# A change to a kernel

A Trainium2 kernel in Tile. Each change is traced through the code before it is run; then its result is given, and at the end why.

## The inputs

From the reference program:

~~~python
D_MODEL = 1024
BATCH = 1
SEQ = 512
DEPTH = 2
GRID_W = 64
CTX_LEN = 256
N_EVEN = (DEPTH + 1) // 2
N_ODD = DEPTH // 2
EPS = 1e-6
ROPE_THETA = 10000.0
Q_BLOCK = 128
ADA_CHUNKS = 6
SSD_HEADS = 16
SSD_HEADDIM = 64
SSD_INNER = SSD_HEADS * SSD_HEADDIM
SSD_GROUPS = 4
SSD_STATE = 128
SSD_CONV = 3
SSD_CHUNK = 128
SSD_CONV_DIM = SSD_INNER + 2 * SSD_GROUPS * SSD_STATE
SSD_COLS = SSD_INNER + SSD_CONV_DIM + 2 * SSD_HEADS
ATT_HEADS = 16
ATT_KV_HEADS = 4
ATT_HEADDIM = 64
ATT_Q = ATT_HEADS * ATT_HEADDIM
ATT_KV = ATT_KV_HEADS * ATT_HEADDIM
ATT_COLS = ATT_Q + 2 * ATT_KV
AB_IN = SSD_COLS + ATT_COLS
AB_OUT = SSD_INNER + ATT_Q
MLA_HEADS = 16
MLA_NOPE = 64
MLA_ROPE = 32
MLA_V = 64
MLA_Q_RANK = 384
MLA_KV_RANK = 256
MLA_IN = MLA_Q_RANK + MLA_KV_RANK + MLA_ROPE
FFN_HIDDEN = -(-(8 * D_MODEL) // (3 * 256)) * 256
kernel_name = 'hybrid_ssd_gqa_mla_prefix_dit'
~~~

The reference program's inputs, by name, type and shape:

~~~text
x: float32 [1, 512, 1024]
c: float32 [1, 1024]
ctx: float32 [1, 256, 1024]
c_ctx: float32 [1024]
ada_w: float32 [2, 1024, 6144]
ada_b: float32 [2, 6144]
norm1_g: float32 [2, 1024]
norm2_g: float32 [2, 1024]
ffn_w_up: float32 [2, 1024, 5632]
ffn_w_down: float32 [2, 2816, 1024]
ab_w_in: float32 [1, 1024, 4640]
ab_w_out: float32 [1, 2048, 1024]
ssd_conv_w: float32 [1, 3, 2048]
ssd_conv_b: float32 [1, 2048]
ssd_a_log: float32 [1, 2, 16]
ssd_dt_bias: float32 [1, 2, 16]
ssd_d: float32 [1, 16]
ssd_norm_g: float32 [1, 1024]
att_q_g: float32 [1, 64]
att_k_g: float32 [1, 64]
mla_w_in: float32 [1, 1024, 672]
mla_q_norm_g: float32 [1, 384]
mla_w_uq: float32 [1, 384, 1536]
mla_kv_norm_g: float32 [1, 256]
mla_w_ukv: float32 [1, 256, 2048]
mla_w_o: float32 [1, 1024, 1024]
final_norm_g: float32 [1024]
~~~

## The kernel

This version passes the check below. Parts that the changes do not touch are left out, as marked.

~~~python
from contextlib import ExitStack
from itertools import islice
import numpy as np
import concourse.bass as bass
import concourse.tile as tile
from concourse import mybir
from concourse._compat import with_exitstack
F32 = mybir.dt.float32
F32R = mybir.dt.float32r
AF = mybir.ActivationFunctionType
ALU = mybir.AluOpType
AX = mybir.AxisListType
PSUM = bass.MemoryType.PSUM
DRAM = bass.MemoryType.DRAM
P = 128
D = 1024
KD = 8
NL = 4
NT = 6
TL = NL * P
TA = NT * P
HID = 2816
EPS = 1e-6
TP = 772
XBC0 = 1024
DT0 = 3072
Q0 = 3104
K0 = 4128
ADA_RATIO = 0.25
ADA_DVE = 0.14
Y_RATIO = 0.07
MLA_DELAY = 0
WO_AHEAD = 2
SPLIT_AHEAD = 4
WA0 = 8
G1 = "b2"
G2 = "mm"
WRAW0 = 1
WHL0 = 1
NORM_DELAY = 0
SSD_STEPS = "s0 l00 s1 l01 s2 l10 s3 l11 s4 y0 l20 s5 l21 y1 l30 l31 y2 y3".split()
SSD_ORDER = ((4, 5, 0, 1, 2, 3), (5, 4, 3, 2, 1, 0))
FFN_PARTS = ((0, 1), (2, 3, 4), (5, 6, 7), (8, 9, 10))
MLA_SCALE = 96.0 ** -0.5
def r32(ap):
    return ap.bitcast(F32)
def tcol(t):
    o = t * P + (t >= NL)
    return slice(o, o + P)
def drive(main, side=None, ratio=1.0, rest=True):
    acc = 0.0
    for _ in main:
        if side is None:
            continue
        acc += ratio
        while acc >= 1.0:
            acc -= 1.0
            if next(side, "end") == "end":
                side = None
                break
    if side is not None and rest:
        for _ in side:
            pass
def chain(*gens):
    for g in gens:
        yield from g
class Halves:
    def __init__(self, src):
        self.src, self.shape = src.rearrange("p k (h s e) -> p k h s e", s=2, e=64), src.shape
    def load(self, nc, t):
        d = t.rearrange("p k (s h e) -> p k s h e", s=2, e=64)
        for k in range(self.shape[1]):
            for s in range(2):
                nc.sync.dma_start(d[:, k, s], self.src[:, k, :, s])
class WStream:
    def __init__(self, k, name):
        self.k, self.name = k, name
        self.plan = []
        self.raw, self.hl = {}, {}
        self.nd = self.ns = 0
        self.nraw, self.nhl = 2, 4
        self.live = 0
        self.pat = "P"
        self.stop = 1 << 30
    def add(self, srcs):
        i = len(self.plan)
        self.plan.extend(srcs)
        return list(range(i, len(self.plan)))
    def dma(self):
        src = self.plan[self.nd]
        t = self.k.f([P] + list(src.shape[1:]), F32, "wr")
        if isinstance(src, Halves):
            src.load(self.k.nc, t)
        else:
            self.k.nc.sync.dma_start(t, src)
        self.raw[self.nd] = t
        self.nd += 1
    def split(self):
# ... lines 99 to 102 left out
        raw = self.raw.pop(i)
# ... lines 104 to 107 left out
        eng.tensor_tensor(lo, raw, r32(hi), op=ALU.subtract)
        self.hl[i] = (hi, lo)
        self.live += 1
        self.ns += 1
    def lim(self, nraw, nhl):
        self.nraw, self.nhl = nraw, nhl
        self.pump()
    def pump(self):
        while True:
            go = False
            while self.nd < min(len(self.plan), self.stop + self.nraw) and len(self.raw) < self.nraw:
                self.dma()
                go = True
            if self.ns < self.nd and self.live < self.nhl and self.ns < self.stop:
                self.split()
                go = True
            if not go:
                return
    def get(self, i):
        while self.ns <= i:
            self.split()
        return self.hl[i]
    def free(self, i):
        if i in self.hl:
            del self.hl[i]
            self.live -= 1
        self.pump()
class Kern:
    def __init__(self, ctx, tc, a, out, dbg=None):
        self.ctx, self.tc, self.nc, self.a, self.out = ctx, tc, tc.nc, a, out
        self.dbg = dbg or {}
        self.n = 0
        self.cp = ctx.enter_context(tc.tile_pool(name="cp", bufs=1))
        self.smp = ctx.enter_context(tc.tile_pool(name="smp", bufs=3))
        self.fp = ctx.enter_context(tc.tile_pool(name="fp", bufs=14))
        self.sp = ctx.enter_context(tc.tile_pool(name="sp", bufs=33))
        self.dp = ctx.enter_context(tc.tile_pool(name="dp", bufs=1, space=DRAM))
        self.pp = None
        self.ep = None
    def nm(self, s):
        self.n += 1
        return f"{s}{self.n}"
    def f(self, shape, dt=F32, name="f"):
        return self.fp.tile(shape, dt, tag="f", name=self.nm(name))
    def s(self, shape, dt=F32, name="s"):
        return self.sp.tile(shape, dt, tag="s", name=self.nm(name))
    def e(self, shape, dt=F32, name="e"):
        return self.ep.tile(shape, dt, tag="e", name=self.nm(name))
    def small(self, n, name="m"):
        return self.smp.tile([P, n], F32, tag=name, bufs=3, name=self.nm(name))
    def med(self, n, name):
        tag = self.mtags.get(name, name)
        return self.mp.tile([P, n], F32, tag=tag, bufs=self.mbufs[tag], name=self.nm(name))
    def meds(self, tags, **bufs):
        self.mtags, self.mbufs = tags, bufs
        return self.tc.tile_pool(name=self.nm("mp"), bufs=1)
    def c(self, shape, dt=F32, name="c"):
        return self.cp.tile(shape, dt, name=self.nm(name))
    def ps(self, name, shape):
        tag = self.ptags.get(name, name)
        if tag == "b2":
            t = self.pA.tile([P, 2, 512], F32, tag=tag, bufs=2, name=self.nm(name))
            return t if shape == [P, 2, 512] else t[:, 0, 0:shape[1]]
        return self.pp.tile(shape, F32, tag=tag, bufs=self.pbufs[tag], name=self.nm(name))
    def psum(self, tags, **bufs):
        self.ptags, self.pbufs = tags, bufs
        return self.tc.tile_pool(name=self.nm("pp"), bufs=1, space=PSUM)
    def dump(self, name, *pairs):
        if name in self.dbg:
            for dst, src in pairs:
                self.nc.sync.dma_start(dst(self.dbg[name]), src)
    def tr(self, out, in_, n=P):
        self.nc.tensor.transpose(out, in_, self.ident[:n, :n])
    def tr_r(self, out, in_, n=P):
        self.nc.tensor.transpose(out.bitcast(F32R), in_, self.identr[:n, :n])
    def rstd(self, ss, n, cols, name="rs"):
        nc = self.nc
        m = self.small(cols, name + "m")
        nc.vector.tensor_scalar(m, ss, 1.0 / n, EPS, op0=ALU.mult, op1=ALU.add)
        r = self.small(cols, name)
        nc.gpsimd.tensor_tensor(r, m, self.mhalf[:, 0:cols], op=ALU.pow)
        return r
    def piece(self, w, kt0, nk, c0, ncols):
        return w[kt0 * P:(kt0 + nk) * P, c0:c0 + ncols].rearrange("(k p) f -> p k f", p=P)
    def block_pieces(self, w, kt0, nk, c0, ncols, per):
        return [self.piece(w, kt0 + i, min(per, nk - i), c0, ncols) for i in range(0, nk, per)]
# ... lines 194 to 211 left out
        self.gd = {}
# ... lines 213 to 217 left out
        self.one = self.c([P, 34], F32, "one")
# ... lines 219 to 243 left out
        row = lambda ap: ap.rearrange("o d h -> o (d h)")
# ... lines 245 to 266 left out
    def setup3(self):
# ... lines 268 to 283 left out
        self.rB = None
    def ada(self, l, ch):
        nc = self.nc
        ps = self.ps("ada", [P, 256])
        ids = self.ada_ids[l, ch]
        for kt in range(KD):
            raw = self.WA.raw_get(ids[kt])
            for j in range(4):
                nc.tensor.matmul(ps[32 * j:32 * j + 32, :], self.sst[:, kt, :],
                                 raw[:, 0, j * 256:(j + 1) * 256], start=(kt == 0), stop=(kt == KD - 1))
            self.WA.raw_free(ids[kt])
            yield
        self.ada_fin(l, ch, ps)
        yield
    def ada_first(self, h):
        nc = self.nc
        ps = self.ps("ada", [P, 256])
        for kt, i in enumerate(self.ada_ids[0, h]):
            raw = self.WA.raw_get(i)
            for j in range(4):
                nc.tensor.matmul(ps[32 * j:32 * j + 32, :], self.sst[:, kt, :],
                                 raw[:, j // 2, (j % 2) * 256:(j % 2 + 1) * 256], start=(kt == 0), stop=(kt == KD - 1))
            self.WA.raw_free(i)
        mr = self.med(256, "mr")
        nc.scalar.activation(mr, ps, AF.Copy)
        pt = self.ps("adaT", [P, 2, 4, 32])
        for cb in range(2):
            self.tr(pt[:, cb].rearrange("p j w -> p (j w)"), mr[:, cb * P:(cb + 1) * P])
        c4 = slice(4 * h, 4 * h + 4)
        for ch in range(2):
            for v in range(2):
                m = self.mod[0][:, ch, v, c4]
                nc.vector.tensor_tensor(m.rearrange("p (j c) -> p c j", c=2), pt[:, :, 2 * ch:2 * ch + 2, v],
                                        self.adab[0][:, ch, c4].rearrange("p (j c) -> p c j", c=2), op=ALU.add)
                if ch:
                    nc.vector.scalar_tensor_tensor(m, in0=m, scalar=1.0, in1=self.n1g[0][:, c4], op0=ALU.add, op1=ALU.mult)
    def ada_dve(self, l, ch, nv):
        nc = self.nc
        ids = self.ada_ids[l, ch]
        nh = len(ids) * nv // KD
        per = len(ids) // nh
        w = D // nh
        nj = 4 // nh
        for h in range(nh):
            acc = self.e([P, nv, w], F32, "acc")
            for n, i in enumerate(ids[h * per:(h + 1) * per]):
                raw = self.WA.raw_get(i)
                for kk in range(raw.shape[1]):
                    kt = n * raw.shape[1] + kk
                    for v in range(nv):
                        c = self.sst[:, kt, v:v + 1]
                        if kt:
                            nc.vector.scalar_tensor_tensor(acc[:, v], in0=raw[:, kk], scalar=c, in1=acc[:, v], op0=ALU.mult, op1=ALU.add)
                        else:
                            nc.vector.tensor_scalar(acc[:, v], raw[:, kk], c, None, op0=ALU.mult)
                    yield
                self.WA.raw_free(i)
            ps = self.ps("ada", [P, 256])
            for j in range(nj):
                for v in range(nv):
                    nc.tensor.matmul(ps[32 * j:32 * j + 32, :], self.one[:, 2 - v:34 - v], acc[:, v, j * 256:(j + 1) * 256],
                                     start=(v == 0), stop=(v == nv - 1))
            self.ada_fin(l, ch, ps, nv, h * nj, nj)
            yield
    def ada_fin(self, l, ch, ps, nv=2, j0=0, nj=4):
        nc = self.nc
        n = 32 * nj
        mr = self.med(256, "mr")
        if ch in (2, 5):
            b = self.med(256, "br")
            nc.vector.memset(b, 0.0)
            for v in range(nv):
                nc.sync.dma_start(b[v:v + 97:32, :], self.a["ada_b"][l, ch * D:(ch + 1) * D].rearrange("(j c) -> j c", j=4))
            nc.vector.tensor_tensor(mr, ps, b, op=ALU.add)
            for v in range(nv):
                row = self.dp.tile([4, 256], F32, name=self.nm("gd"))
                nc.sync.dma_start(row, mr[v:v + 97:32, :])
                self.gd[l, ch, v] = row
            return
        nc.scalar.activation(mr[0:n, :], ps[0:n, :], AF.Copy)
        pt = self.ps("adaT", [P, 2, nj, 32])
        for cb in range(2):
            self.tr(pt[:, cb].rearrange("p j w -> p (j w)"), mr[0:n, cb * P:(cb + 1) * P], n)
        g = self.n1g[l] if ch == 1 else self.n2g[l]
        for v in range(nv):
            m = self.mod[l][:, ch, v, 2 * j0:2 * (j0 + nj)]
            b = self.adab[l][:, ch, 2 * j0:2 * (j0 + nj)]
            nc.vector.tensor_tensor(m.rearrange("p (j c) -> p c j", c=2), pt[:, :, :, v],
                                    b.rearrange("p (j c) -> p c j", c=2), op=ALU.add)
            if ch in (1, 4):
                nc.vector.scalar_tensor_tensor(m, in0=m, scalar=1.0, in1=g[:, 2 * j0:2 * (j0 + nj)], op0=ALU.add, op1=ALU.mult)
    def gate(self, l, ch, v):
        out = self.e([P, D], F32, "gate")
        self.nc.sync.dma_start(out, self.gd[l, ch, v].rearrange("j c -> (j c)").unsqueeze(0).broadcast_to([P, D]))
        return out
    def norm_half(self, xt, xn, s2, nb):
        c = slice(nb * 512, nb * 512 + 512)
        self.nc.scalar.activation(xn[:, c], xt[:, c], AF.Square, scale=D ** -0.5, accum_out=s2[:, nb:nb + 1])
    def rstd2(self, s2):
        nc = self.nc
        m = self.small(1, "rsm")
        nc.vector.tensor_scalar(m, s2[:, 0:1], s2[:, 1:2], EPS, op0=ALU.add, op1=ALU.add)
        r = self.small(1, "rs")
        nc.gpsimd.tensor_tensor(r, m, self.mhalf[:, 0:1], op=ALU.pow)
        return r
    def norm_b(self, xn, t, hi, lo, A, B):
        nc = self.nc
        for h in range(2):
# ... lines 392 to 402 left out
            for i in range(4):
                kt = 4 * h + i
                d = slice(t * P, (t + 1) * P)
                self.split(hf[:, i * P:(i + 1) * P], hi[kt][:, d], lo[kt][:, d], nc.vector if i % 2 else nc.gpsimd)
    def split(self, src, hi, lo, eng=None):
        nc = self.nc
        nc.scalar.activation(hi, src, AF.Copy)
        (eng or nc.gpsimd).tensor_tensor(lo, src, r32(hi), op=ALU.subtract)
    def pairtiles(self, n, name):
        return [self.s([P, TA], F32R, name + "h") for _ in range(n)], [self.s([P, TA], F32R, name + "l") for _ in range(n)]
    def gemm_t(self, hi, lo, k0, ids, tiles, ncols, evac, W=None, last_free=True):
        nc = self.nc
        W = W or self.W
        nk = sum(W.plan[i].shape[1] for i in ids)
        for ti, t in enumerate(tiles):
            ps = self.ps("g", [P, ncols])
            n = 0
            for i in ids:
                wh, wl = W.get(i)
                for kk in range(wh.shape[1]):
                    kt = k0 + n
                    if callable(hi):
                        h, l = hi(kt, t), lo(kt, t)
                    else:
                        h, l = hi[kt][:, t * P:(t + 1) * P], lo[kt][:, t * P:(t + 1) * P]
                    nc.tensor.matmul(ps, h, wh[:, kk, :], start=(n == 0), stop=False)
                    nc.tensor.matmul(ps, h, wl[:, kk, :], start=False, stop=False)
                    nc.tensor.matmul(ps, l, wh[:, kk, :], start=False, stop=(n == nk - 1))
                    n += 1
                    if n < nk:
                        yield
                if last_free and ti == len(tiles) - 1:
                    W.free(i)
            evac(t, ps)
            yield
    def plan(self):
        a = self.a
        self.W = WStream(self, "W")
        self.WA = AdaStream(self)
        W = self.W
        win, wout = a["ab_w_in"][0], a["ab_w_out"][0]
        self.ada_ids = {}
        for l, ch in ((0, 0), (0, 1), (0, 2), (0, 3), (0, 4), (0, 5), (1, 0), (1, 1), (1, 2), (1, 3), (1, 4), (1, 5)):
            if l == 0 and ch < 2:
                w = a["ada_w"][0][:, 0:2 * D].rearrange("(k p) (c h f) -> h k p c f", p=P, c=2, h=2)
                self.ada_ids[l, ch] = self.WA.add([w[ch, kt] for kt in range(KD)])
            elif l and ch < 2:
                self.ada_ids[l, ch] = self.WA.add([self.piece(a["ada_w"][l], kt, 2, ch * D + h * 512, 512)
                                                   for h in range(2) for kt in range(0, KD, 2)])
            else:
                self.ada_ids[l, ch] = self.WA.add([self.piece(a["ada_w"][l], kt, 1, ch * D, D) for kt in range(KD)])
        bp = self.block_pieces
        self.i_xbc = []
        for g in range(4):
            x = W.add(bp(win, 0, KD, XBC0 + 256 * g, 256, 4))
            b = W.add(bp(win, 0, KD, XBC0 + 1024 + P * g, P, 8))
            c = W.add(bp(win, 0, KD, XBC0 + 1536 + P * g, P, 8))
            self.i_xbc.append((x, b, c))
        self.i_z = [W.add(bp(win, 0, KD, 512 * i, 512, 2)) for i in range(2)]
        self.i_kv = W.add(bp(win, 0, KD, K0, 512, 2))
        self.i_q = [W.add(bp(win, 0, KD, Q0 + 512 * i, 512, 2)) for i in range(2)]
        self.i_wo = [None] * 3
        for h, k0, n in ((1, KD, KD), (0, 0, 4), (2, 4, 4)):
            self.i_wo[h] = [W.add(bp(wout, k0, n, 512 * i, 512, 2)) for i in range(2)]
        self.i_up, self.i_dn = {}, {}
        self.plan_ffn(0)
        mi = a["mla_w_in"][0]
        self.i_mi = [W.add(bp(mi, 0, KD, 384, 288, 3)), W.add(bp(mi, 0, KD, 0, 384, 2))]
        self.i_mg = []
        for g in range(4):
# ... lines 473 to 476 left out
    def plan_ffn(self, l):
        a, W, bp = self.a, self.W, self.block_pieces
        up, dn = a["ffn_w_up"][l], a["ffn_w_down"][l]
        for p, pairs in enumerate(FFN_PARTS):
            for j in pairs:
                self.i_up[l, j] = (W.add(bp(up, 0, KD, 256 * j, 256, 4)), W.add(bp(up, 0, KD, HID + 256 * j, 256, 4)))
            self.i_dn[l, p] = [W.add(bp(dn, 2 * pairs[0], 2 * len(pairs), 512 * i, 512, 2)) for i in range(2)]
    def first_h(self):
        nc, a = self.nc, self.a
        xts = []
        for t in range(NT):
            src = a["x"][0, t * P:(t + 1) * P, :] if t < NL else a["ctx"][0, (t - NL) * P:(t - NL + 1) * P, :]
            xt = [self.s([P, 512], F32, "x0") for _ in range(2)]
            for h in range(2):
                nc.sync.dma_start(xt[h], src[:, h * 512:(h + 1) * 512])
                if self.first:
                    self.first.pop(0)()
            xts.append(xt)
        self.WA.n = WA0
# ... lines 496 to 537 left out
        self.WA.n = 3
# ... lines 539 to 556 left out
    def dt_gemm(self, kt, src):
        nc = self.nc
        if kt == 0:
            self.dt_ps = self.ps("xps", [P, TL]), self.ps("ada", [P, 256])
        j = kt % 4
        for ps, c0, n in zip(self.dt_ps, (0, TL), (TL, 256)):
            nc.tensor.matmul(ps[32 * j:32 * j + 32, :], self.wdt[:, kt, :], src[:, c0:c0 + n], start=(kt < 4), stop=(kt >= 4))
        if kt == KD - 1:
            raw = self.s([P, TA], F32, "dtr")
            nc.scalar.activation(raw[:, 0:TL], self.dt_ps[0], AF.Copy)
            nc.vector.tensor_copy(raw[:, TL:TA], self.dt_ps[1])
            self.dt_raw, self.dt_ps = raw, None
    def dt_prep(self):
        nc = self.nc
        V = nc.vector
# ... lines 572 to 599 left out
        ps = self.ps("acs", [P, 4, NT * 16])
# ... lines 601 to 624 left out
    def conv_tile(self, ids, m0, ct):
        nc = self.nc
        V = nc.vector
        lat, cx = self.ps("cl", [P, TL]), self.ps("cc", [P, 256])
        raw = self.s([P, TP], F32, "xr")
# ... lines 630 to 647 left out
    def to_tok(self, xc, name):
        nc = self.nc
        o = self.s([P, NT, P], F32, name)
        for t0, n in ((0, 4), (4, 2)):
            ps = self.ps("tk", [P, n, P])
            for i in range(n):
                self.tr(ps[:, i, :], xc[:, tcol(t0 + i)])
            if t0:
                nc.scalar.activation(o[:, t0:t0 + n, :], ps, AF.Copy)
            else:
                nc.vector.tensor_copy(o[:, t0:t0 + n, :], ps)
        return o
    def xbc(self, g):
        x, b, c = self.i_xbc[g]
        d = {}
        xs = []
        for j in range(2):
            xs.append((yield from self.conv_tile(x, P * j, 2 * g + j)))
            if j:
                for i in x:
                    self.W.free(i)
            yield
        d["B"] = yield from self.conv_tile(b, 0, 8 + g)
        self.W.free(b[0])
        d["x"] = [self.to_tok(xs[j], "xk") for j in range(2)]
        xs.clear()
        yield
        d["C"] = yield from self.conv_tile(c, 0, 12 + g)
        self.W.free(c[0])
        d["Bk"] = self.to_tok(d["B"], "Bk")
        self.grp[g] = d
        yield
    def ssd(self, g):
        nc = self.nc
        V, G = nc.vector, nc.gpsimd
# ... lines 683 to 740 left out
        def inner(hh, dr):
# ... lines 742 to 747 left out
            L = self.s([P, NT, P], F32, "L")
# ... lines 749 to 758 left out
        def ydiag(hh):
            yd = self.ps("yd", [P, NT, 64])
            M, (pr, e) = Ms.pop((hh, 0)), divmod(hh, 2)
            del Ms[hh, 1]
            for c in range(NT):
                nc.tensor.matmul(yd[:, c, :], M[:, c, :], xk[pr][:, c, e * 64:e * 64 + 64], start=True, stop=True)
            yv = ys[pr][:, :, e * 64:e * 64 + 64]
            V.tensor_tensor(yv, yd, yv, op=ALU.add)
        for step in SSD_STEPS:
# ... lines 768 to 773 left out
            yield
    def z_gemm(self, i):
        nc = self.nc
        def evac(t, ps):
            y2 = self.s([P, 512], F32, "y2")
            self.y2[t].append(y2)
            th = self.med(512, "zt")
            nc.scalar.activation(th, ps, AF.Tanh, scale=0.5)
            nc.vector.scalar_tensor_tensor(th, in0=th, scalar=1.0, in1=ps, op0=ALU.add, op1=ALU.mult)
            for j in range(4):
                c = 4 * i + j
                nc.vector.scalar_tensor_tensor(y2[:, j * P:(j + 1) * P], in0=th[:, j * P:(j + 1) * P], scalar=0.5,
                                               in1=self.y[c][:, t, :], op0=ALU.mult, op1=ALU.mult)
            if i:
                self.finish_y(t)
        yield from self.gemm_t(self.hi, self.lo, 0, self.i_z[i], range(NT), 512, evac)
# ... lines 790 to 802 left out
    def rope_tables(self):
        nc, G = self.nc, self.nc.gpsimd
        raw = self.s([P, 2, NL, 64], F32, "rope")
        nc.sync.dma_start(raw, self.a["cst_rope"])
        self.rt = {}
        for key, g in (("q", self.qg), ("k", self.kg)):
            t = self.s([P, 2, NL, 64], F32, "rt")
            G.tensor_tensor(t[:, 0], raw[:, 0], g.unsqueeze(1).to_broadcast([P, NL, 64]), op=ALU.mult)
            G.tensor_tensor(t[:, 1, :, 0:32], raw[:, 1, :, 0:32], g[:, 32:64].unsqueeze(1).to_broadcast([P, NL, 32]), op=ALU.mult)
            G.tensor_tensor(t[:, 1, :, 32:64], raw[:, 1, :, 32:64], g[:, 0:32].unsqueeze(1).to_broadcast([P, NL, 32]), op=ALU.mult)
            self.rt[key] = (t, g)
    def head_norm(self, ps, t, nh, key, dst):
# ... lines 815 to 835 left out
        for j in range(nh // 2):
            G.tensor_tensor(dst[j][:, t, :].rearrange("p (h e) -> p h e", h=2), xg[:, 2 * j:2 * j + 2, :],
                            x2[:, 2 * j:2 * j + 2, :], op=ALU.add)
    def kv_gemm(self):
        nc = self.nc
        self.kt = [self.e([P, NT, P], F32, "k") for _ in range(2)]
        self.v = [self.e([P, NT, P], F32, "v") for _ in range(2)]
        def evac(t, ps):
            for j in range(2):
                nc.scalar.activation(self.v[j][:, t, :], ps[:, 256 + j * P:256 + (j + 1) * P], AF.Copy)
            self.head_norm(ps[:, 0:256], t, 4, "k", self.kt)
        yield from self.gemm_t(self.hi, self.lo, 0, self.i_kv, range(NT), 512, evac)
    def q_gemm(self, i):
        def evac(t, ps):
            if t == 0:
                for j in range(4):
                    self.qt[4 * i + j] = self.s([P, NT, P], F32, "q")
            self.head_norm(ps, t, 8, "q", self.qt[4 * i:4 * i + 4])
        yield from self.gemm_t(self.hi, self.lo, 0, self.i_q[i], range(NT), 512, evac)
    def stack(self, src, swap=False):
        nc = self.nc
        st = self.s([P, NT, 2, 64], F32R, "qs")
        nc.scalar.activation(st[:, :, 0, :], src, AF.Copy)
        nc.gpsimd.tensor_tensor(st[:, :, 1, :], src, r32(st[:, :, 0, :]), op=ALU.subtract)
        out = [self.stack_T(st)]
        if swap:
            s2 = self.s([P, NT, 2, 64], F32R, "qs")
            nc.gpsimd.tensor_tensor(s2[:, :, 0, :], src, r32(st[:, :, 0, :]), op=ALU.subtract)
            nc.scalar.activation(s2[:, :, 1, :], r32(st[:, :, 0, :]), AF.Copy)
            out.append(self.stack_T(s2))
        return out
# ... lines 867 to 881 left out
        m, tiles, nkt, k0, scale = u["m"], u["tiles"], u["nkt"], u["k0"], u["scale"]
# ... lines 883 to 955 left out
    def attention0(self):
        self.oh, self.ol = [None] * 8, [None] * 8
        kst, qst = {}, {}
        def prep(m):
            kv = m // 2
            if m % 2 == 0:
                kst[kv] = self.stack(self.kt[kv // 2][:, :, (kv % 2) * 64:(kv % 2) * 64 + 64], True)
                yield
            qst[m] = []
            for a in range(2):
                qst[m] += self.stack(self.qt[m][:, :, a * 64:a * 64 + 64])
                yield
            self.oh[m], self.ol[m] = self.s([P, TA], F32R, "oh"), self.s([P, TA], F32R, "ol")
        def unit(m, tiles, nkt, k0):
            kv = m // 2
            def out(o, R):
                d = slice(tiles[0] * P, tiles[0] * P + 256)
                of = self.med(256, "of")
                self.nc.vector.tensor_tensor(of, o, R, op=ALU.mult)
                self.split(of, self.oh[m][:, d], self.ol[m][:, d])
            def scores(a, t, out, c0, w):
                for i in range(2):
                    self.nc.tensor.matmul(out, qst[m][a][:, t * P:(t + 1) * P], kst[kv][i][:, c0:c0 + w],
                                          start=(i == 0), stop=(i == 1))
            return {"m": m, "tiles": tiles, "nkt": nkt, "k0": k0, "scale": 1.0, "scores": scores,
                    "v": lambda a, c: self.v[kv // 2][:, c, (kv % 2) * 64:(kv % 2) * 64 + 64],
                    "out": out, "ptile": lambda: self.e([P, TA], F32, "Pm")}
        units = []
        for m in range(8):
            us = [unit(m, (0, 1), 6, 0), unit(m, (4, 5), 2, 4), unit(m, (2, 3), 6, 0)]
            if m == 0:
                us[0]["prep"] = lambda: prep(0)
            if m < 7:
                us[1]["side"], us[1]["nside"] = lambda m=m: prep(m + 1), 3
            units += us
        yield from self.attend_all(units)
        self.kt = self.v = None
    def split_o(self, ms):
        for m in ms:
            h, l = self.s([P, TL], F32R, "oh"), self.s([P, TL], F32R, "ol")
            self.split(self.ot[m], h, l, self.nc.vector if m % 2 else self.nc.gpsimd)
            self.ot[m] = None
            self.oh[m], self.ol[m] = h, l
            yield
    def add_gated(self, t, nb, ps, gate):
        nc = self.nc
        tmp = self.med(512, "gt")
        c = slice(nb * 512, nb * 512 + 512)
        nc.vector.tensor_tensor(tmp, ps, gate[0 if t < NL else 1][:, c], op=ALU.mult)
        (nc.vector if nb else nc.gpsimd).tensor_tensor(self.x[t][:, c], self.x[t][:, c], tmp, op=ALU.add)
    def out_gemm(self, hi, lo, k0, ids2, tiles, gate, after=None):
        pend = []
        def evac(nb):
            def f(t, ps):
                self.add_gated(t, nb, ps, gate)
                if after:
                    g = after(t, nb)
                if after and nb:
                    pend.append(g)
                    while len(pend) > NORM_DELAY:
                        pend.pop(0)()
            return f
        if after:
            for t in tiles:
                for nb in range(2):
                    yield from self.gemm_t(hi, lo, k0, ids2[nb], [t], 512, evac(nb), last_free=t == tiles[-1])
        else:
            for nb in range(2):
                yield from self.gemm_t(hi, lo, k0, ids2[nb], tiles, 512, evac(nb))
        while pend:
            pend.pop(0)()
    def begin_norm(self, l, ch):
        self.nh, self.nl = self.pairtiles(KD, "h")
        live = {}
        def after(t, nb):
            v = 0 if t < NL else 1
            if nb == 0:
                live[t] = self.f([P, D], F32, "xn") if t % 3 else self.e([P, D], F32, "xn"), self.small(2, "s2")
            xn, s2 = live[t]
            self.norm_half(self.x[t], xn, s2, nb)
            if nb == 0:
                return None
            del live[t]
            self.nc.scalar.activation(xn, self.x[t], AF.Copy, scale=self.rstd2(s2))
            return lambda: self.norm_b(xn, t, self.nh, self.nl, self.mod[l][:, ch + 1, v, :], self.mod[l][:, ch, v, :])
        return after
    def ffn(self, l, nt, gate, after):
        nc = self.nc
        self.hi, self.lo = self.nh, self.nl
        w = nt * P
        banks = lambda: self.ps("gu", [P, 2, 512])
        banks_c = lambda: self.ps("gc", [P, 2, 256]) if nt > NL else None
        def free(ids):
            for i in ids:
                self.W.free(i)
        def act(gu, gc):
            sg = self.s([P, TA], F32, "sg")
            nc.scalar.activation(sg[:, 0:TL], gu[:, 0, :], AF.Silu)
            nc.vector.tensor_tensor(sg[:, 0:TL], sg[:, 0:TL], gu[:, 1, :], op=ALU.mult)
            if gc is not None:
                nc.scalar.activation(sg[:, TL:TA], gc[:, 0, :], AF.Silu)
                nc.vector.tensor_tensor(sg[:, TL:TA], sg[:, TL:TA], gc[:, 1, :], op=ALU.mult)
            h, lo = self.s([P, TA], F32R, "hh"), self.s([P, TA], F32R, "hl")
            self.split(sg[:, 0:w], h[:, 0:w], lo[:, 0:w])
            hh.append(h)
            hl.append(lo)
        for p, pairs in enumerate(FFN_PARTS):
            hh, hl = [], []
            for j in pairs:
                ids2 = self.i_up[l, j]
                if j == 0:
                    gu = [banks(), banks()]
                    for c in (0, 256):
                        for m in range(2):
                            for x in range(2):
                                yield from self.mm_w([(gu[m][:, x, c:c + 256], c, c + 256)], ids2[x], m * P)
                    for m in range(2):
                        gc = banks_c()
                        for x in range(2):
                            if gc is not None:
                                yield from self.mm_w([(gc[:, x, :], TL, TA)], ids2[x], m * P)
                            if m:
                                free(ids2[x])
                        act(gu[m], gc)
                        yield
                else:
                    for m in range(2):
                        gu, gc = banks(), banks_c()
                        for x in range(2):
                            outs = [(gu[:, x, :], 0, TL)] + ([(gc[:, x, :], TL, TA)] if gc is not None else [])
                            yield from self.mm_w(outs, ids2[x], m * P)
                            if m:
                                free(ids2[x])
                        act(gu, gc)
                        yield
            last = p == len(FFN_PARTS) - 1
            if last:
                self.hi = self.lo = self.nh = self.nl = None
            yield from self.out_gemm(hh, hl, 0, self.i_dn[l, p], range(nt), gate, after() if last else None)
    def cq_at(self, s, i, t):
        return self.cqT[s][t // 2][:, i, (t % 2) * P:(t % 2 + 1) * P]
    def mla_in(self):
        nc = self.nc
        V = nc.vector
        hi, lo = self.nh, self.nl
        self.ckvT = [[self.s([P, TA], F32R, "cvT") for _ in range(2)] for _ in range(2)]
        self.cqT = [[self.s([P, 3, 2 * P], F32R, "cqT") for _ in range(2)] for _ in range(2)]
        shared = self.s([P, 14, 32], F32, "shared")
# ... lines 1104 to 1106 left out
        def norm(t, ps, n, g, dst):
# ... lines 1108 to 1111 left out
            r = self.rstd(ss, n, 1)
            if n == 256 and t == 0:
                nc.scalar.activation(self.small(1, "ex"), ss, AF.Exp, scale=0.0)
            V.tensor_scalar(xc[:, 0:n], ps, r, None, op0=ALU.mult)
            def fin():
                pT = self.ps("mT", [P, k, P])
                for i in range(k):
                    self.tr(pT[:, i, :], xc[:, i * P:(i + 1) * P])
                hf = self.med(512, "hf")
                for i in range(k):
                    V.tensor_scalar(hf[:, i * P:(i + 1) * P], pT[:, i, :], g[:, i:i + 1], None, op0=ALU.mult)
                    self.split(hf[:, i * P:(i + 1) * P], dst(0, i, t), dst(1, i, t))
            return fin
        def ckv(s, i, t):
            return self.ckvT[s][i][:, t * P:(t + 1) * P]
        def evac1(t, ps):
            while len(pend) > MLA_DELAY:
                pend.pop(0)()
            nc.scalar.activation(self.kpe[:, t, :], ps[:, 256:288], AF.Copy)
            pend.append(norm(t, ps[:, 0:256], 256, self.mkvg, ckv))
        def evac2(t, ps):
            while len(pend) > MLA_DELAY:
                pend.pop(0)()
            pend.append(norm(t, ps, 384, self.mqg, self.cq_at))
# ... lines 1136 to 1139 left out
        raw = self.mrt
# ... lines 1141 to 1162 left out
    def fill(self, n):
        for x in range(2):
            self.nc.vector.tensor_copy(self.kb[n][x][64:96, :], self.kb[0][x][64:96, :])
    def switch(self):
        self.pb.close()
        self.pp = self.pb.enter_context(self.psum({"S": "b2", "PTp": "b1", "O": "b1", "mTp": "b1", "mT": "b1", "g": "b1", "gv": "b1"}, b1=4))
# ... lines 1169 to 1172 left out
        ch, cl = self.ckvT
# ... lines 1174 to 1186 left out
        def evac_q(t, ps):
            pv = ps.rearrange("p (h e) -> p h e", h=4)
            qd = q96[t // 2][:, t % 2]
            nc.scalar.activation(qd[:, :, 0:64], pv[:, :, 0:64], AF.Copy)
            t2 = self.med(P, "qp2").rearrange("p (h e) -> p h e", h=4)
            sn, cs = self.mrt[:, 1, t:t + 1], self.mrt[:, 0, t:t + 1]
            for o in (0, 16):
                nc.vector.tensor_tensor(t2[:, :, o:o + 16], pv[:, :, 80 - o:96 - o], sn[:, :, o:o + 16].to_broadcast([P, 4, 16]), op=ALU.mult)
            nc.vector.tensor_tensor(qd[:, :, 64:96], pv[:, :, 64:96], cs.to_broadcast([P, 4, 32]), op=ALU.mult)
            nc.gpsimd.tensor_tensor(qd[:, :, 64:96], qd[:, :, 64:96], t2, op=ALU.add)
# ... lines 1197 to 1204 left out
        ch, cl = self.ckvT
# ... lines 1206 to 1221 left out
    def mla_units(self):
        nc = self.nc
        st, ob = {}, [None]
        def prep(m):
            g, pr = m // 2, m % 2
            q96 = self.mq[g]
            QT = []
# ... lines 1229 to 1246 left out
        def unit(m, tiles):
            g, pr = m // 2, m % 2
            def scores(a, t, out, c0, w):
                KT, QT = st[m]
                (qh, ql), (kh, kl) = QT[a], KT[a]
                d, c = slice(t * P, (t + 1) * P), slice(c0, c0 + w)
                nc.tensor.matmul(out, qh[:, d], kh[:, c], start=True, stop=False)
                nc.tensor.matmul(out, qh[:, d], kl[:, c], start=False, stop=False)
                nc.tensor.matmul(out, ql[:, d], kh[:, c], start=False, stop=True)
# ... lines 1256 to 1260 left out
        for m in range(8):
# ... lines 1262 to 1264 left out
            if m == 7:
                us[0]["side"], us[0]["nside"] = lambda: self.split_o(range(SPLIT_AHEAD // 2)), 3
                us[1]["side"], us[1]["nside"] = lambda: self.split_o(range(SPLIT_AHEAD // 2, SPLIT_AHEAD)), 3
            elif m % 2:
                us[0]["side"], us[0]["nside"] = lambda m=m: self.mla_keys(m + 1), 3
                us[1]["side"], us[1]["nside"] = lambda m=m: prep(m + 1), 3
            else:
                us[0]["side"], us[0]["nside"] = lambda m=m: chain(self.mla_keys(m + 1), *([self.mla_v(m // 2 + 1)] if m < 6 else []), prep(m + 1)), 8
                if m < 6:
                    us[1]["side"], us[1]["nside"] = lambda m=m: chain(self.mla_q(m // 2 + 1)), 12
            units += us
        return units
    def run(self):
        nc, a, ctx = self.nc, self.a, self.ctx
        self.plan()
        W = self.W
        self.setup()
        self.yd = self.dp.tile([TA, D], F32, name="yscr")
# ... lines 1283 to 1285 left out
        self.ep = ea.enter_context(self.tc.tile_pool(name="ea", bufs=12))
        self.mp = ea.enter_context(self.meds({"zt": "th", "sq": "th", "junk": "th", "hf": "th", "mr": "yt", "br": "yt", "selw": "yt", "rb": "yt", "of": "hn", "rs": "hn"},
                                             th=2, yt=2, hn=4))
        with self.psum({"ada": "sg", "vt": "tk", "xps": "st", "adaT": "tk", "dtT": "tk", "acs": "tk", "acsp": "tk",
                        "cbp": "st", "yd": "st", "g": "cl", "qTp": "tk"}, cl=2, cc=1, sg=2, st=2, tk=1) as self.pp:
            self.first_h()
            W.lim(2, 5)
            x0 = self.xbc(0)
            for _ in range(4):
                next(x0)
            self.dt_prep()
            drive(x0)
            for g in range(3):
                drive(self.xbc(g + 1), self.ssd(g), 0.9)
            W.lim(2, 4)
            W.pat = "PV"
            drive(self.z_gemm(0), self.ssd(3), 0.7)
            drive(self.z_gemm(1))
            W.stop = self.i_wo[1][0][0] + 1
            self.rope_tables()
            drive(self.kv_gemm())
            drive(self.q_gemm(0))
            att = self.attention0()
            drive(self.q_gemm(1), islice(att, 3), 0.25, False)
            self.hi = self.lo = None
        self.pA = ctx.enter_context(self.tc.tile_pool(name="pA", bufs=1, space=PSUM))
        with self.psum({"S": "b2", "PTp": "pt", "O": "o", "qTp": "pt", "ada": "ad", "adaT": "o", "nT": "o"},
                       pt=2, o=1, ad=1) as self.pp:
            self.WA.stop = 6 * KD
            def ahead():
                W.stop = self.i_wo[1][0][0] + WO_AHEAD
                W.pump()
                yield
            ada = chain(*[self.ada(0, c) for c in (2, 3, 4, 5)], ahead())
            next(ada)
            drive(att, ada, ADA_RATIO)
        ea.close()
        self.ep = ctx.enter_context(self.tc.tile_pool(name="eb", bufs=9))
        self.mp = ctx.enter_context(self.meds({"mc": "gt", "kp2": "hf", "qp2": "hf", "rb": "gt", "rs": "gt", "mr": "gt", "br": "hf"}, hf=2, gt=2))
        self.phase_b()
    def load_y(self):
        self.yT = self.pairtiles(KD, "Y")
        yt = []
        for t in range(NT + 1):
            if t < NT:
                yt.append(self.f([P, D], F32, "yr"))
                self.nc.sync.dma_start(yt[t], self.yd[t * P:(t + 1) * P, :])
            if t:
                self.norm_b(yt[t - 1], t - 1, *self.yT, self.ssdg, None)
                yt[t - 1] = None
            yield
    def phase_b(self):
        nc, a, W = self.nc, self.a, self.W
        mix = lambda: self.psum({"S": "b2", "gu": "b2", "gc": "tp", "gps": "tp", "nT": "tp",
                                 "mT": "tp", "gv": "tp", "g": "mm", "ada": "mm", "adaT": "tp"}, mm=2, tp=2)
        pb = self.pb = ExitStack()
        self.pp = pb.enter_context(mix())
        gate = [self.gate(0, 2, v) for v in range(2)]
        W.stop = 1 << 30
        W.lim(2, 4)
        self.x = []
        for t in range(NT):
            xt = self.e([P, D], F32, "x")
            nc.sync.dma_start(xt, a["x"][0, t * P:(t + 1) * P, :] if t < NL else a["ctx"][0, (t - NL) * P:(t - NL + 1) * P, :])
            self.x.append(xt)
        self.ptags["g"] = G1
        drive(self.out_gemm(self.oh, self.ol, 0, self.i_wo[1], (0, 1, 4, 5, 2, 3), gate), self.load_y(), Y_RATIO)
        self.ptags["g"] = "mm"
        self.oh = self.ol = None
        W.lim(2, 5)
        drive(self.out_gemm(*self.yT, 0, self.i_wo[0], range(NT), gate))
        drive(self.out_gemm(*self.yT, 4, self.i_wo[2], range(NT), gate, self.begin_norm(0, 3)))
        self.yT = None
        self.dumpx("x1")
        gate = [self.gate(0, 5, v) for v in range(2)]
        W.lim(2, 5)
        self.WA.n, self.WA.stop = 2, 12 * KD
        drive(self.ffn(0, NT, gate, lambda: self.begin_norm(1, 0)),
              chain(*[self.ada_dve(1, c, 2 if c < 2 else 1) for c in range(6)]), ADA_DVE)
        self.dumpx("x2")
        self.mv, self.mq, self.ot, self.oh, self.ol = {}, {}, [None] * 8, [None] * 8, [None] * 8
        W.lim(2, 4)
        W.stop = self.i_mo[0][0][0] + 1
        drive(self.mla_in())
        W.lim(2, 2)
        v0 = self.mla_v(0)
        drive(islice(v0, 6), None)
        self.switch()
        drive(chain(v0, self.kpe_T(), self.mla_keys(0), self.mla_q(0)))
        drive(self.attend_all(self.mla_units()))
        pb.close()
        self.pp = pb.enter_context(mix())
        W.stop = 1 << 30
        drive(self.split_o(range(SPLIT_AHEAD, 8)))
        W.lim(2, 5)
        gate = [self.gate(1, 2, 0)]
        self.ptags["g"] = G2
        drive(self.out_gemm(self.oh, self.ol, 0, self.i_mo[0], range(NL), gate))
        self.ptags["g"] = "mm"
        drive(self.out_gemm(self.oh, self.ol, 4, self.i_mo[1], range(NL), gate, self.begin_norm(1, 3)))
        self.oh = self.ol = None
        self.dumpx("x3")
        W.lim(2, 5)
        gate = [self.gate(1, 5, 0)]
        drive(self.ffn(1, NL, gate, self.final))
        pb.close()
    def final(self):
        nc = self.nc
        fg = self.e([P, D], F32, "fg")
        nc.sync.dma_start(fg, self.a["final_norm_g"].unsqueeze(0).broadcast_to([P, D]))
        live = {}
        def after(t, nb):
            if nb == 0:
                live[t] = self.e([P, D], F32, "xn"), self.small(2, "s2")
            xn, s2 = live[t]
            self.norm_half(self.x[t], xn, s2, nb)
            if nb == 0:
                return None
            del live[t]
            r = self.rstd2(s2)
            for c in (slice(0, 512), slice(512, D)):
                nc.vector.scalar_tensor_tensor(xn[:, c], in0=self.x[t][:, c], scalar=r, in1=fg[:, c], op0=ALU.mult, op1=ALU.mult)
                nc.sync.dma_start(self.out[0, t * P:(t + 1) * P, c], xn[:, c])
            return lambda: None
        return after
    def dumpx(self, name):
        if name in self.dbg:
            for t in range(NT):
                self.nc.sync.dma_start(self.dbg[name][t * P:(t + 1) * P, :], self.x[t])
class AdaStream:
    def __init__(self, k):
        self.k, self.plan, self.raw, self.nd, self.n, self.stop = k, [], {}, 0, 3, 2 * KD
    def add(self, srcs):
        i = len(self.plan)
        self.plan.extend(srcs)
        return list(range(i, len(self.plan)))
    def prefetch(self, n):
        while self.nd < self.stop and len(self.raw) < n:
            t = self.k.f([P] + list(self.plan[self.nd].shape[1:]), F32, "wa")
            self.k.nc.sync.dma_start(t, self.plan[self.nd])
            self.raw[self.nd] = t
            self.nd += 1
    def raw_get(self, i):
        self.prefetch(self.n)
        return self.raw[i]
    def raw_free(self, i):
        del self.raw[i]
        self.prefetch(self.n)
@with_exitstack
def hybrid_kernel(ctx: ExitStack, tc: tile.TileContext, a, out, dbg=None):
    Kern(ctx, tc, a, out, dbg).run()
TCKW = {"schedule_with_timeline_sim": True}
_INS = ['x', 'c', 'ctx', 'c_ctx', 'ada_w', 'ada_b', 'norm1_g', 'norm2_g', 'ffn_w_up', 'ffn_w_down', 'ab_w_in',
        'ab_w_out', 'ssd_conv_w', 'ssd_conv_b', 'ssd_a_log', 'ssd_dt_bias', 'ssd_d', 'ssd_norm_g', 'att_q_g',
        'att_k_g', 'mla_w_in', 'mla_q_norm_g', 'mla_w_uq', 'mla_kv_norm_g', 'mla_w_ukv', 'mla_w_o', 'final_norm_g']
def rope(n_freq):
    f32 = np.float32
    tok = np.arange(TL)
    row, col = (tok // 64).astype(f32), (tok % 64).astype(f32)
    inv = (f32(10000.0) ** (-np.arange(n_freq, dtype=f32) / f32(n_freq))).astype(f32)
    ang = np.concatenate([row[:, None] * inv, col[:, None] * inv], axis=-1).astype(f32)
    cs, sn = np.cos(ang), np.sin(ang)
    t = np.stack([np.concatenate([cs, cs], -1), np.concatenate([-sn, sn], -1)], 0).astype(f32)
    return np.ascontiguousarray(t.reshape(2, NL, P, 4 * n_freq).transpose(2, 0, 1, 3))
def constants():
    i = np.arange(P)
    tri = np.stack([i[:, None] <= i[None, :], i[:, None] >= i[None, :], np.ones((P, P), bool)], 1)
    sel = np.concatenate([np.eye(32, dtype=np.float32)] * 2, 0)
    return {"cst_ident": np.eye(P, dtype=np.float32), "cst_tri": tri.astype(np.float32),
            "cst_sel": sel,
            "cst_rope": rope(16), "cst_mrope": rope(8)}
def kernel(**inputs):
# ... lines 1458 to 1463 left out
    for n, v in arrays.items():
        ap = nc.dram_tensor(n, v.shape, mybir.dt.from_np(v.dtype), kind="ExternalInput").ap()
        aps[n[3:-5] if n.startswith("in_") else n] = ap
    out = nc.dram_tensor("out_0_dram", (1, TL, D), F32, kind="ExternalOutput").ap()
# ... lines 1468 to 1472 left out
~~~

## The check

Each version is built for the chip and then run in the instruction-level simulator with its race detector on. The run must end, and the outputs must be finite and agree with the reference within bounds. A version can fail by a data race, a semaphore race, a deadlock, NaN or inf, wrong values, a read of memory that it has not written, or a refusal by the build. The simulator fills memory that was never written with NaN and refuses most reads of bytes that still belong to an earlier tile. Tile gives a tile its slot at its first write; tiles of one tag take their slots in the order in which the code first writes them, while other ready work may be reordered; a deadlock over slots is found when the kernel is built. The race detector takes semaphore waits and drains, with what follows from them, as order. Queue order serves between TensorE's matmuls and transposes, except in the row-tile case below; on another engine it does not order a compute instruction's write after an earlier compute instruction's read, whatever the distance. It also counts as data races, when nothing orders them, two engines on one PSUM bank and 32-partition quadrant, reads included; two matmuls from different row tiles of one tiling mode into one bank and quadrant; and two Pool instructions in which different Q7 cores both read or both write the same 16 partitions, the cores being counted from each operand's start partition. A wait on an engine's compute instruction covers its earlier compute instructions. Most reads of SBUF or PSUM bytes last written under another tensor's name are refused, padding included.

## Change 1, to the kernel above

~~~diff
--- before.py
+++ after.py
@@ -28,7 +28,12 @@
 K0 = 4128
 ADA_RATIO = 0.25
 ADA_DVE = 0.14
-Y_RATIO = 0.07
+Y_RATIO = 0.3
+AHEAD = 150
+WA1 = 3
+ADA1 = 0.25
+WA2 = 2
+WL2 = 5
 MLA_DELAY = 0
 WO_AHEAD = 2
 SPLIT_AHEAD = 4
@@ -325,7 +330,7 @@
         w = D // nh
         nj = 4 // nh
         for h in range(nh):
-            acc = self.e([P, nv, w], F32, "acc")
+            acc = [self.e([P, w], F32, "acc") for _ in range(nv)]
             for n, i in enumerate(ids[h * per:(h + 1) * per]):
                 raw = self.WA.raw_get(i)
                 for kk in range(raw.shape[1]):
@@ -333,15 +338,15 @@
                     for v in range(nv):
                         c = self.sst[:, kt, v:v + 1]
                         if kt:
-                            nc.vector.scalar_tensor_tensor(acc[:, v], in0=raw[:, kk], scalar=c, in1=acc[:, v], op0=ALU.mult, op1=ALU.add)
+                            nc.vector.scalar_tensor_tensor(acc[v], in0=raw[:, kk], scalar=c, in1=acc[v], op0=ALU.mult, op1=ALU.add)
                         else:
-                            nc.vector.tensor_scalar(acc[:, v], raw[:, kk], c, None, op0=ALU.mult)
+                            nc.vector.tensor_scalar(acc[v], raw[:, kk], c, None, op0=ALU.mult)
                     yield
                 self.WA.raw_free(i)
             ps = self.ps("ada", [P, 256])
             for j in range(nj):
                 for v in range(nv):
-                    nc.tensor.matmul(ps[32 * j:32 * j + 32, :], self.one[:, 2 - v:34 - v], acc[:, v, j * 256:(j + 1) * 256],
+                    nc.tensor.matmul(ps[32 * j:32 * j + 32, :], self.one[:, 2 - v:34 - v], acc[v][:, j * 256:(j + 1) * 256],
                                      start=(v == 0), stop=(v == nv - 1))
             self.ada_fin(l, ch, ps, nv, h * nj, nj)
             yield
@@ -446,7 +451,7 @@
             if l == 0 and ch < 2:
                 w = a["ada_w"][0][:, 0:2 * D].rearrange("(k p) (c h f) -> h k p c f", p=P, c=2, h=2)
                 self.ada_ids[l, ch] = self.WA.add([w[ch, kt] for kt in range(KD)])
-            elif l and ch < 2:
+            elif l == 0 or ch < 2:
                 self.ada_ids[l, ch] = self.WA.add([self.piece(a["ada_w"][l], kt, 2, ch * D + h * 512, 512)
                                                    for h in range(2) for kt in range(0, KD, 2)])
             else:
@@ -1088,6 +1093,8 @@
                                 free(ids2[x])
                         act(gu, gc)
                         yield
+            if p == 0:
+                gate = gate()
             last = p == len(FFN_PARTS) - 1
             if last:
                 self.hi = self.lo = self.nh = self.nl = None
@@ -1299,26 +1306,23 @@
                 drive(self.xbc(g + 1), self.ssd(g), 0.9)
             W.lim(2, 4)
             W.pat = "PV"
-            drive(self.z_gemm(0), self.ssd(3), 0.7)
+            drive(self.z_gemm(0), self.ssd(3), 0.6)
             drive(self.z_gemm(1))
             W.stop = self.i_wo[1][0][0] + 1
             self.rope_tables()
-            drive(self.kv_gemm())
-            drive(self.q_gemm(0))
+            self.WA.n, self.WA.stop = WA1, 3 * KD
+            drive(chain(self.kv_gemm(), self.q_gemm(0)), self.ada_dve(0, 2, 2), ADA1)
             att = self.attention0()
             drive(self.q_gemm(1), islice(att, 3), 0.25, False)
             self.hi = self.lo = None
         self.pA = ctx.enter_context(self.tc.tile_pool(name="pA", bufs=1, space=PSUM))
         with self.psum({"S": "b2", "PTp": "pt", "O": "o", "qTp": "pt", "ada": "ad", "adaT": "o", "nT": "o"},
                        pt=2, o=1, ad=1) as self.pp:
-            self.WA.stop = 6 * KD
             def ahead():
                 W.stop = self.i_wo[1][0][0] + WO_AHEAD
                 W.pump()
                 yield
-            ada = chain(*[self.ada(0, c) for c in (2, 3, 4, 5)], ahead())
-            next(ada)
-            drive(att, ada, ADA_RATIO)
+            drive(att, chain(iter(range(AHEAD)), ahead()))
         ea.close()
         self.ep = ctx.enter_context(self.tc.tile_pool(name="eb", bufs=9))
         self.mp = ctx.enter_context(self.meds({"mc": "gt", "kp2": "hf", "qp2": "hf", "rb": "gt", "rs": "gt", "mr": "gt", "br": "hf"}, hf=2, gt=2))
@@ -1349,19 +1353,26 @@
             nc.sync.dma_start(xt, a["x"][0, t * P:(t + 1) * P, :] if t < NL else a["ctx"][0, (t - NL) * P:(t - NL + 1) * P, :])
             self.x.append(xt)
         self.ptags["g"] = G1
-        drive(self.out_gemm(self.oh, self.ol, 0, self.i_wo[1], (0, 1, 4, 5, 2, 3), gate), self.load_y(), Y_RATIO)
+        self.WA.n, self.WA.stop = WA2, 5 * KD
+        ada = chain(self.ada_dve(0, 3, 2), self.ada_dve(0, 4, 2))
+        def o_end():
+            self.oh = self.ol = None
+            W.lim(2, WL2)
+            yield from self.out_gemm(*self.yT, 0, self.i_wo[0], range(NT), gate)
+        drive(chain(self.out_gemm(self.oh, self.ol, 0, self.i_wo[1], (0, 1, 4, 5, 2, 3), gate), o_end()), chain(self.load_y(), ada), Y_RATIO)
         self.ptags["g"] = "mm"
-        self.oh = self.ol = None
         W.lim(2, 5)
-        drive(self.out_gemm(*self.yT, 0, self.i_wo[0], range(NT), gate))
         drive(self.out_gemm(*self.yT, 4, self.i_wo[2], range(NT), gate, self.begin_norm(0, 3)))
         self.yT = None
         self.dumpx("x1")
-        gate = [self.gate(0, 5, v) for v in range(2)]
         W.lim(2, 5)
         self.WA.n, self.WA.stop = 2, 12 * KD
-        drive(self.ffn(0, NT, gate, lambda: self.begin_norm(1, 0)),
-              chain(*[self.ada_dve(1, c, 2 if c < 2 else 1) for c in range(6)]), ADA_DVE)
+        ada5 = self.ada_dve(0, 5, 2)
+        def gate5():
+            drive(ada5)
+            return [self.gate(0, 5, v) for v in range(2)]
+        drive(self.ffn(0, NT, gate5, lambda: self.begin_norm(1, 0)),
+              chain(ada5, *[self.ada_dve(1, c, 2 if c < 2 else 1) for c in range(6)]), ADA_DVE)
         self.dumpx("x2")
         self.mv, self.mq, self.ot, self.oh, self.ol = {}, {}, [None] * 8, [None] * 8, [None] * 8
         W.lim(2, 4)
@@ -1387,7 +1398,7 @@
         self.dumpx("x3")
         W.lim(2, 5)
         gate = [self.gate(1, 5, 0)]
-        drive(self.ffn(1, NL, gate, self.final))
+        drive(self.ffn(1, NL, lambda: gate, self.final))
         pb.close()
     def final(self):
         nc = self.nc
~~~

### Trace

1. Diff inventory, in order.
 - Constants: `Y_RATIO` becomes 0.3; `AHEAD`, `WA1`, `ADA1`, `WA2`, `WL2` are new.
 - `ada_dve`: `acc` goes from one `[P, nv, w]` tile to a list of `nv` tiles `[P, w]`, tag "e".
 - `plan`: pieces of (0,2) to (0,5) change from eight `[P,1,1024]` to eight `[P,2,512]`.
 - `ffn`: `gate = gate()` at `p == 0`.
 - `run`: `ada_dve(0, 2, 2)` runs beside `kv_gemm` and `q_gemm(0)`, in the first PSUM pool and pool "ea". The `self.ada` chain beside attention goes, and `iter(range(AHEAD))` spaces out `ahead()`.
 - `phase_b`: (0,3) and (0,4) run beside the output projection, and (0,5) beside the first FFN. `gate5` finishes it and loads the gates.
 - The last `ffn` call takes `lambda: gate`.

2. Plan indices. For l = 0, ch = 2 the list runs over `h in range(2)` and `kt in range(0, KD, 2)`: 2 × 4 = 8 ids. Each earlier chunk has 8 ids, so (0,2) owns ids 16..23 and `self.WA.stop = 3 * KD` = 24 covers it. With 5·KD = 40, ids 24..39 are (0,3) and (0,4). With 12·KD = 96 the rest follow. A prefetch never stops short of an id that `raw_get` asks for, so there is no missing key.

3. The accumulators of `ada_dve(0, 2, 2)`. `nh = len(ids) * nv // KD` = 8·2//8 = 2; `per` = 4; `w = D // nh` = 512; `nj = 4 // nh` = 2.
 - First trip, h = 0, n = 0, kk = 0: kt = 0, and `tensor_scalar(acc[v], raw[:, 0], c, ...)` writes `[P,512]` for v = 0 and 1.
 - Middle, n = 2, kk = 0: kt = 4, added.
 - Last, n = 3, kk = 1: kt = 7.
 Every element of both tiles is written at kt = 0 before it is read, and the shapes agree with `raw[:, kk]`. The weights are the columns `ch*D + h*512 ...`, as the half needs.

4. The matmuls. `for j in range(nj)` gives j = 0, 1 only. Outputs are `ps[0:32, :]` and `ps[32:64, :]`, each with `start=(v == 0)`. The operand `self.one[:, 2 - v:34 - v]` has 32 columns. Column tiles 0 and 32 lie in different quadrants, so their zero regions do not clear each other: the Trainium skill's PSUM page puts a zero region at bank × quadrants written. So this loop writes only partitions 0 to 63 of this `ps` tile.

5. Does `ada_fin` respect those limits for ch = 2? The call is `self.ada_fin(l, ch, ps, nv, h * nj, nj)`, with nj = 2 and j0 = 0, then 2. The branch `if ch in (2, 5):` is printed whole and unchanged. It runs `nc.vector.tensor_tensor(mr, ps, b, op=ALU.add)` over all of `ps`, a `[P, 256]` tile, and returns without using `n`, `j0` or `nj`.
 Partitions 64 to 127 of `ps` are therefore read though no instruction wrote them under this tile's name. In the passing kernel this branch was reached from `self.ada` (j over 4) or from `ada_dve(1, c, 1)`, where nh = 8·1//8 = 1 and nj = 4; both fill 128 rows.

6. What do those rows hold? `ps("ada", ...)` maps to tag "sg", bufs 2. Earlier tiles there, such as the `ps` of `ada_first`, covered 128 partitions, as did `dt_ps[1]` in `dt_gemm`. The new tile takes one of the two slots, so rows 64 to 127 still carry bytes last written under another tile's name. No memset of `ps` exists; the `memset` there is on `b`. The VectorE read is then refused, on any schedule, at h = 0.

7. Would the values survive if the read went through? `mr[v:v+97:32, :]` takes rows v, v+32, v+64, v+96, the last two stale. `self.gd[l, ch, v] = row` is then overwritten at h = 1, whose rows 0 and 32 hold columns 512 to 1023 but get the bias of j = 0 and 1. The first gate would be wrong too. (0,5) repeats both faults later.

8. (0,3) and (0,4) take the other branch: `mr[0:n, :]` from `ps[0:n, :]` with n = 64, `pt` as `[P, 2, nj, 32]`, and `self.mod[l][:, ch, v, 2*j0:2*(j0+nj)]`, four columns per half. All written rows are the ones read, and both halves land. That route is sound.

9. Slots of "eb", bufs 9. In `phase_b` there are 2 gates and 6 `x` tiles, then `acc[0]` and `acc[1]`: ten tiles live in program order. Does the build deadlock?
 `acc[1]` needs a release. The gates are read until the `i_wo[2]` product, whose `add_gated` comes later in the code. `acc[0]` is read by (j=0, v=0) and (j=1, v=0); neither needs `acc[1]` in data, so ready work may be reordered to finish `acc[0]` first, with four raw pieces held among the 14 "f" slots. Alternatively the gates may be released early by reordered work, but `W` loads share tag "f" with the pieces. Whether the scheduler finds a way out cannot be formed from the printed lines; a deadlock here is possible, not certain.

10. Generators. At `p == 0`, `gate5` calls `drive(ada5)` while the side chain is suspended at a yield, so `ada5` is not executing; it runs to its end, and the chain then sees it exhausted. `j == 0` parts in `ffn` do not use `gate`. The second `ffn` call gets a list from its lambda. `o_end` reads `self.yT` when it begins; `load_y` sets it on its first step, early at ratio 0.3. Nothing breaks in these.

11. Dropping `self.ada` for (0,2) to (0,5) removes its matmuls and DMAs together with their dependencies, which Tile generates; no hand-written wait went with them. Parts of `attend_all` and `ssd` are unseen and do not carry the finding.

12. Weighing. The read of PSUM partitions 64 to 127 in `ada_fin` for (0,2) is certain on every schedule and comes before phase B executes. The wrong gate values would follow only if that read passed. The ten "e" tiles against nine slots could stop the build before any run, which is the main rival. The forecast is a refused read of another tile's bytes.

Verdict before the run: it reads memory that it has not written, or goes out of bounds (chance of passing: 3 in 100).

### Result

The version deadlocked.

~~~text
DeadlockException: Deadlock detected!
Tile acc1655_7508 (needed by I-7514, InstTensorScalarPtr from kernel.py::343) is waiting for a slot of tag 'e' of pool 'eb' (bufs=9); all of that tag's slots are held by acc1654_7507, gate1587_7141, gate1588_7143, x1595_7157, x1596_7159, x1597_7161, x1598_7163, x1599_7165, x1600_7167.
Tile wl1675_7623 (needed by I-7625, InstTensorTensor from kernel.py::113) is waiting for a slot of tag 'f' of pool 'fp' (bufs=14); all of that tag's slots are held by wa1656_7509, wa1657_7511, wa1660_7542, wa1663_7573, wa1673_7615, wh1664_7580, wh1667_7594, wh1670_7606, wh1674_7622, wl1665_7581, wl1668_7595, wl1671_7607, wr1669_7598, wr1672_7610.
Tile g1689_7713 (needed by I-7714, InstMatmult from kernel.py::433) is waiting for a slot of tag 'b2' of pool 'pA' (bufs=2); all of that tag's slots are held by g1678_7631, g1684_7675.
If the tiles on a line above must be live at the same time, raise bufs= for their tag or give some of them another tag.
  line 1479, in kernel: with tile.TileContext(nc, schedule_with_timeline_sim=True) as tc:
~~~

## Trying a fix

Step 9 found it: acc1655 is its `acc[1]`, and the nine "eb" holders are gates 1587 and 1588, x1595 to x1600 and acc1654. One `[P, nv, w]` tile there needs one slot. Steps 5 to 7 give the gate fault to mend with it; `ADA_DVE` must cover (0,5).

~~~diff
--- before.py
+++ after.py
@@ -28,5 +28,5 @@
 K0 = 4128
 ADA_RATIO = 0.25
-ADA_DVE = 0.14
+ADA_DVE = 0.17
 Y_RATIO = 0.3
 AHEAD = 150
@@ -331,5 +331,9 @@
         nj = 4 // nh
         for h in range(nh):
-            acc = [self.e([P, w], F32, "acc") for _ in range(nv)]
+            if (l, ch) == (0, 2):
+                acc = [self.e([P, w], F32, "acc") for _ in range(nv)]
+            else:
+                at = self.e([P, nv, w], F32, "acc")
+                acc = [at[:, v] for v in range(nv)]
             for n, i in enumerate(ids[h * per:(h + 1) * per]):
                 raw = self.WA.raw_get(i)
@@ -359,10 +363,11 @@
             nc.vector.memset(b, 0.0)
             for v in range(nv):
-                nc.sync.dma_start(b[v:v + 97:32, :], self.a["ada_b"][l, ch * D:(ch + 1) * D].rearrange("(j c) -> j c", j=4))
-            nc.vector.tensor_tensor(mr, ps, b, op=ALU.add)
+                nc.sync.dma_start(b[v:v + n - 31:32, :], self.a["ada_b"][l, ch * D + j0 * 256:ch * D + (j0 + nj) * 256].rearrange("(j c) -> j c", j=nj))
+            nc.vector.tensor_tensor(mr[0:n, :], ps[0:n, :], b[0:n, :], op=ALU.add)
             for v in range(nv):
-                row = self.dp.tile([4, 256], F32, name=self.nm("gd"))
-                nc.sync.dma_start(row, mr[v:v + 97:32, :])
-                self.gd[l, ch, v] = row
+                if j0 == 0:
+                    row = self.dp.tile([4, 256], F32, name=self.nm("gd"))
+                    self.gd[l, ch, v] = row
+                nc.sync.dma_start(self.gd[l, ch, v][j0:j0 + nj, :], mr[v:v + n - 31:32, :])
             return
         nc.scalar.activation(mr[0:n, :], ps[0:n, :], AF.Copy)
~~~

Two gates, six x tiles and one accumulator make nine in "eb", at the existing 4 KiB slot size; (0,2) keeps 2 KiB tiles in "ea". Gates now read 64 rows per half and keep both halves. The side work should end before the last normalisation wants its slot. The yields of the unseen `mm_w`, and the 14 "f" slots, remain the risk, which looks moderate. Chance of passing: 79 in 100.

The patched version passed the check.

The run confirms that the patched version builds without the slot deadlock and passes the check; it was not run on a chip. The patch cures the fault. What it gives up is separate release of the two accumulators in "eb". "`ADA_DVE` must cover (0,5)" does not hold for completion: `gate5` drives `ada5` to its end at any ratio, and `drive` with `rest=True` finishes the later chunks. The ratio sets how early those chunks end, and so whether an accumulator is still in "eb" when the last normalisation wants a slot there. The value 0.17 rests on the yields of the left-out `mm_w`; no run tested that hunk, or the gate hunk, alone.

## Why change 1 failed

Tile's rule decides: a tile waits for a free slot of its tag, and no order of ready work helps if each release depends on that wait. Every `raw[:, kk]` serves both v = 0 and v = 1, so without `acc[1]` the ada pieces keep their "f" slots. `W` shares that tag, so the low half of a weight split finds none. The projection stalls and the gates, read by each `add_gated` up to the `i_wo[2]` product, are not released, which leaves `acc[1]` waiting. Before the change one tile held both accumulators for layer-1 chunks 0 and 1, and the layer-0 chunks 2 to 5 used `self.ada`, which takes no "e" tile.

On a chip. The build stops while the instructions are being ordered, so no program exists and nothing reaches a chip.

The trace in hindsight. Step 9 counted ten tiles for nine slots, then stopped at "possible, not certain". Its escape, to "finish `acc[0]` first", would need both matmul readers of `acc[0]` to run. The second (j = 1, v = 0) comes after (j = 0, v = 1) in TensorE's queue order on the same PSUM bank, and that one needs `acc[1]`. The message lists acc1654 among the holders but does not say which of its readers was left, so this step is inferred. For the other escape, an early release of the gates, following the pieces into tag "f" would have closed the cycle, because `for v in range(nv)` reads each piece for `acc[1]` too. Its "four raw pieces" left out the one that `raw_free` prefetches for the next half.

Step 12 saw that the ten tiles could stop the build before any run, yet forecast the refused read. A deadlock over slots is found at the build, so it is met before any read. Its "before phase B executes" compared run times only.

The faults of steps 5 to 7 stand in the code of change 1, but the build stopped before a run could show them. The patched version mends them along with the slot count, and no run shows them alone.

To carry over. When one tile of a tag is split into several, add up the tiles of that tag live at the same point against `bufs`. If they exceed it, follow what the waiting tile's missing operations keep held in other tags until the chain either frees a slot or returns to the start.
